# A change to a kernel

A Trainium2 kernel in Tile. Each change is traced through the code before it is run; then its result is given, and at the end why.

## The inputs

From the reference program:

~~~python
D_MODEL = 1024
BATCH = 1
SEQ = 256
DEPTH = 4
DEC_BATCH = 8
DEC_SEQ = 1
PAST_LEN = 2048
PAGE_SIZE = 128
N_MIXERS = 3
N_A = (DEPTH + 2) // 3
N_B = (DEPTH + 1) // 3
N_C = DEPTH // 3
CONV_A_W = 3
POOL_WINDOWS = (2, 4, 8, 16)
N_POOL_GROUPS = len(POOL_WINDOWS)
POOL_GROUP = D_MODEL // N_POOL_GROUPS
POOL_HIST = max(POOL_WINDOWS) - 1
CONV_C_W = 31
C_INNER = D_MODEL
MLP_HIDDEN = 4 * D_MODEL
EPS = 1e-6
kernel_name = "hybrid_conv_pool_conformer_decoder_step"
_first_inputs = setup_inputs
_narrow_inputs = setup_inputs
~~~

The reference program's inputs, by name, type and shape:

~~~text
x_prompt: float32 [1, 256, 1024]
x_sample: float32 [8, 1, 1024]
state_conv_a: float32 [2, 8, 2, 1024]
state_pool: float32 [1, 8, 15, 1024]
state_conv_c: float32 [1, 8, 30, 1024]
norm_mix_g: float32 [4, 1024]
norm_mlp_g: float32 [4, 1024]
norm_final_g: float32 [1024]
a_w_in: float32 [2, 1024, 3072]
a_conv_w: float32 [2, 3, 1024]
a_w_out: float32 [2, 1024, 1024]
b_w_group: float32 [1, 4, 256, 256]
b_scale: float32 [1, 1024]
c_w_pw1: float32 [1, 1024, 2048]
c_b_pw1: float32 [1, 2048]
c_conv_w: float32 [1, 31, 1024]
c_conv_b: float32 [1, 1024]
c_ln_g: float32 [1, 1024]
c_ln_b: float32 [1, 1024]
c_w_pw2: float32 [1, 1024, 1024]
c_b_pw2: float32 [1, 1024]
mlp_w1: float32 [4, 1024, 4096]
mlp_w2: float32 [4, 4096, 1024]
~~~

## The kernel

This version passes the check below. Parts that the changes do not touch are left out, as marked.

~~~python
from contextlib import ExitStack
import concourse.bass as bass
import concourse.tile as tile
from concourse import mybir
from concourse._compat import with_exitstack
from concourse.masks import make_identity
F32 = mybir.dt.float32
F32R = mybir.dt.float32r
AF = mybir.ActivationFunctionType
ALU = mybir.AluOpType
D = 1024
NB = D // 128
SEQ = 256
DB = 8
T = SEQ + DB
EPS = 1e-6
HID = 4096
RING = 5
STAGE = 3
EARLY = 10
@with_exitstack
def decoder_trunk(ctx: ExitStack, tc: tile.TileContext, i, o):
    nc = tc.nc
    P = 128
    const = ctx.enter_context(tc.tile_pool(name="const", bufs=1))
    wst = ctx.enter_context(tc.tile_pool(name="wst", bufs=STAGE))
    wsp = ctx.enter_context(tc.tile_pool(name="wsp", bufs=RING))
    act = ctx.enter_context(tc.tile_pool(name="act", bufs=1))
    tmp = ctx.enter_context(tc.tile_pool(name="tmp", bufs=2))
    io = ctx.enter_context(tc.tile_pool(name="io", bufs=2))
    pmm = ctx.enter_context(tc.tile_pool(name="pmm", bufs=6, space=bass.MemoryType.PSUM))
    pst = ctx.enter_context(tc.tile_pool(name="pst", bufs=1, space=bass.MemoryType.PSUM))
    ptp = ctx.enter_context(tc.tile_pool(name="ptp", bufs=1, space=bass.MemoryType.PSUM))
    ctx.enter_context(tc.manual_schedule())
    ident = const.tile([P, P], F32, name="ident")
    ones = const.tile([P, P], F32, name="ones")
    scratch = const.tile([P, 1], F32, name="scratch")
    def unit(w, r0, c0):
        return w[r0:r0 + 1024, c0:c0 + 256].rearrange("(k p) c -> p k c", p=P)
    units = []
    def mixer_units(layer):
        kind = layer % 3
        if kind == 0:
            w, wo = i["a_w_in"][layer // 3], i["a_w_out"][layer // 3]
            for j in range(4):
                for part in (1, 2, 0):
                    units.append(unit(w, 0, part * D + j * 256))
            for j in range(4):
                units.append(unit(wo, 0, j * 256))
        elif kind == 1:
            units.append(i["b_w_group"][0].rearrange("g (k p) e -> p (g k) e", p=P))
        else:
            for j in range(4):
                for part in (1, 0):
                    units.append(unit(i["c_w_pw1"][0], 0, part * D + j * 256))
            for j in range(4):
                units.append(unit(i["c_w_pw2"][0], 0, j * 256))
    def mlp_units(layer):
        for h in range(2):
            for j in range(8):
                units.append(unit(i["mlp_w1"][layer], 0, h * 2048 + j * 256))
            for j in range(4):
                for g in range(2):
                    units.append(unit(i["mlp_w2"][layer], h * 2048 + g * 1024, j * 256))
    for layer in range(4):
        mixer_units(layer)
# ... lines 67 to 74 left out
    def load_to(n):
        while nxt_load[0] < min(n, len(units)):
            u = nxt_load[0]
            t = wst.tile([P, 8, 256], F32, tag="wst", name="wst")
            if u == 0:
                nc.sync.dma_start(out=t[:, 0:4], in_=units[u][:, 0:4])
                load_xin(1)
                nc.sync.dma_start(out=t[:, 4:8], in_=units[u][:, 4:8])
            else:
                nc.sync.dma_start(out=t, in_=units[u])
            staged[u] = t
            nxt_load[0] += 1
    def split_to(n):
        while nxt_split[0] < min(n, len(units)):
            u = nxt_split[0]
            nxt_split[0] += 1
            background.extend((u, k) for k in range(0, 8, 2))
    def piece(u, k):
        if k == 0:
            load_to(u + STAGE)
            split[u] = (
                wsp.tile([P, 8, 256], F32R, tag="whi", name="whi"),
                wsp.tile([P, 8, 256], F32R, tag="wlo", name="wlo"),
# ... lines 98 to 103 left out
        if k == 6:
            staged.pop(u)
    def pump(n, more=True):
        n += min(n, max(0, len(background) - 4)) * more
        for _ in range(min(n, len(background))):
            piece(*background.pop(0))
    def next_unit(begun=False):
        u = taken[0]
        taken[0] += 1
        while background and background[0][0] <= u and not begun:
            piece(*background.pop(0))
        split.pop(u - 1, None)
        return split[u]
    def done_units():
        split_to(taken[0] + RING)
    tails = []
    def tick():
        while tails:
            tails.pop(0)()
    later = []
    lag = [0]
    def run_later(n):
        for _ in range(min(n, len(later))):
            later.pop(0)()
    def mm(ps, w, c, k, xh, xl, n, first, last):
        hi, lo = w
        s = slice(c * P, (c + 1) * P)
        nc.tensor.matmul(ps[:, :n], hi[:, k, s], xh[:, :n], start=first, stop=False)
        nc.tensor.matmul(ps[:, :n], hi[:, k, s], xl[:, :n], start=False, stop=False)
        nc.tensor.matmul(ps[:, :n], lo[:, k, s], xh[:, :n], start=False, stop=last)
    def psum():
        return pmm.tile([P, 512], F32, tag="mm", name="mm")
    nc.gpsimd.memset(ones, 1.0)
    make_identity(nc, ident)
    xin = wsp.tile([P, 2, D], F32, tag="whi", name="xin")
    early = wsp.tile([P, 2, D], F32, tag="wlo", name="early")
    xs, sta = early[:DB, 0], early[:32, 1]
    vrows = io.tile([P, 5, P], F32, tag="io", name="vrows")
    pv = const.tile([P, 424], F32, name="pv")
    def load_xin(h):
        s = slice(h * 512, (h + 1) * 512)
        nc.sync.dma_start(out=xin[:, :, s], in_=i["x_prompt"][0, :, s].rearrange("(b p) d -> p b d", p=P))
    def load_vec(slot, r0, v):
        nc.sync.dma_start(out=vrows[r0:r0 + v.shape[0], slot, :], in_=v)
    def rows(ap):
        return ap.rearrange("l (k p) -> (l k) p", p=P)
# ... lines 150 to 162 left out
    nc.sync.dma_start(out=sta, in_=i["state_conv_a"].rearrange("l b t d -> (l b t) d"))
    V0 = {"mix": 0, "acw": 32, "mlp": 80, "fin": 112, "bsc": 120, "bpw1": 128, "cb": 144, "lng": 152, "lnb": 160,
          "bpw2": 168, "ccw": 176}
    def col(name, k):
        c = V0[name] + k
        return pv[:, c:c + 1]
    def vectors(slots):
        ps, c0 = psum(), slots[0][2]
        for slot, n, c in slots:
            nc.tensor.transpose(ps[:, c - c0:c - c0 + n], vrows[0:n, slot, :], ident[:n, :n])
        nc.vector.tensor_copy(out=pv[:, c0:c + n], in_=ps[:, 0:c - c0 + n])
    xall = act.tile([P, NB, T], F32, name="xall")
    x = [xall[:, k, :] for k in range(NB)]
    xh = [act.tile([P, T + DB], F32R, name=f"xh{k}") for k in range(NB)]
    xl = [act.tile([P, T + DB], F32R, name=f"xl{k}") for k in range(NB)]
    acc = act.tile([P, T], F32, name="acc")
    r = act.tile([P, T], F32, name="r")
    r2 = act.tile([P, T], F32, name="r2")
    def split_x(src, g, h, l):
        if g is None:
            nc.scalar.copy(h, src)
            tails.append(
                lambda: nc.vector.tensor_tensor(out=l, in0=src, in1=h.bitcast(F32), op=ALU.subtract)
            )
        else:
            nc.scalar.activation(h, src, AF.Copy, scale=g)
            tails.append(
                lambda: nc.vector.scalar_tensor_tensor(
                    out=l, in0=src, scalar=g, in1=h.bitcast(F32), op0=ALU.mult, op1=ALU.subtract
                )
            )
    def add_square(k):
        if k == 0:
            nc.scalar.activation(acc, x[k], AF.Square)
        else:
            sq = tmp.tile([P, T], F32, tag="sq", name="sq")
            nc.scalar.activation(sq, x[k], AF.Square)
            nc.gpsimd.tensor_tensor(out=acc, in0=acc, in1=sq, op=ALU.add)
    def x_ready(k, g):
        split_x(x[k], g(k), xh[k][:, :T], xl[k][:, :T])
        add_square(k)
    def rsqrt(v, s, out):
        nc.scalar.activation(s, v, AF.Sqrt)
        nc.vector.reciprocal(out, s)
        nc.vector.tensor_tensor(out=s, in0=out, in1=out, op=ALU.mult)
        nc.vector.scalar_tensor_tensor(out=s, in0=s, scalar=-0.5, in1=v, op0=ALU.mult, op1=ALU.mult)
        nc.vector.scalar_tensor_tensor(out=out, in0=s, scalar=1.5, in1=out, op0=ALU.add, op1=ALU.mult)
    def mean(out, sums):
        nc.vector.tensor_scalar(out=out, in0=sums, scalar1=1.0 / D, scalar2=EPS, op0=ALU.mult, op1=ALU.add)
    def root_table():
        nc.scalar.activation(scratch, ones[:, 0:1], AF.Sqrt)
    def root_tiles(n):
        return (
            tmp.tile([P, n], F32, tag="rv", name="rv", bufs=1),
            tmp.tile([P, n], F32, tag="rs", name="rs", bufs=1),
        )
    def stat_chain():
        ss = pst.tile([P, T], F32, tag="st", name="st")
        nc.tensor.matmul(ss, ones, acc, start=True, stop=True)
        v, s = root_tiles(T)
        mean(v, ss)
        rsqrt(v, s, r)
    def opening_unit(uh, ul, parts=None):
        w = next_unit(parts is not None)
        pss = [psum(), psum()]
        for k in range(NB):
            if parts:
                parts(k)
            elif k == NB - 1:
                tick()
            for c in range(2):
                mm(pss[c], w, c, k, uh[k], ul[k], T, k == 0, k == NB - 1)
        done_units()
        return pss
    def behind(evac, c, ps, flush=False, splits=2):
        if len(later) > lag[0]:
            run_later(1)
        rest = evac(c, ps)
        if flush:
            rest()
            tick()
            pump(splits, False)
        else:
            pump(splits)
            tick()
            rest()
    def blocks(uh, ul, evac, flush=False):
        w = next_unit()
        for c in range(2):
            ps = psum()
            for k in range(NB):
                mm(ps, w, c, k, uh[k], ul[k], T, k == 0, k == NB - 1)
            if c == 1:
                done_units()
            behind(evac, c, ps, flush and c == 1)
    def ahead(uh, ul, between, within):
        w = next_unit()
        pss = [psum(), psum()]
        for c in range(2):
            for k in range(NB):
                if c == 1 and k == 2:
                    within()
                mm(pss[c], w, c, k, uh[k], ul[k], T, k == 0, k == NB - 1)
            if c == 0:
                between()
        done_units()
        return pss
    def opened(pss, evac):
        for c in range(2):
            behind(evac, c, pss[c])
    def wave(n, uh, ul, before, late=0, pss=None):
        ws = [next_unit() for _ in range(n)]
        pss = pss or [psum() for _ in range(2 * n)]
        for k in range(NB):
            before(k)
            for lows in (False, True):
                for j, ps in enumerate(pss):
                    (hi, lo), s = ws[j // 2], slice(j % 2 * P, (j % 2 + 1) * P)
                    if lows:
                        nc.tensor.matmul(ps[:, :T], hi[:, k, s], ul[k][:, :T], start=False, stop=k == NB - 1)
                    else:
                        nc.tensor.matmul(ps[:, :T], hi[:, k, s], uh[k][:, :T], start=k == 0, stop=False)
                        nc.tensor.matmul(ps[:, :T], lo[:, k, s], uh[k][:, :T], start=False, stop=False)
        for j in range(2 * n - late, 2 * n):
            pss.append(psum())
            for k in range(NB):
                mm(pss[j], ws[j // 2], j % 2, k, uh[k], ul[k], T, k == 0, k == NB - 1)
        done_units()
        return pss
    def load_x(k):
        ps = psum()
# ... lines 294 to 306 left out
    apre = [const.tile([P, NB, DB], F32, name=f"apre{l}") for l in range(2)]
    cpre = const.tile([P, NB, DB], F32, name="cpre")
    held = {}
    def prepare_a():
        st = sta
        ps = psum()
        for k in range(NB):
            nc.tensor.transpose(ps[:, k * 32:(k + 1) * 32], st[:, k * P:(k + 1) * P], ident[:32, :32])
        sa = tmp.tile([P, NB, 2, DB, 2], F32, tag="sa", name="sa", bufs=1)
        nc.vector.tensor_copy(out=sa.rearrange("p k l b t -> p (k l b t)"), in_=ps[:, :256])
        for l in range(2):
            part = tmp.tile([P, NB, DB], F32, tag="sp", name="sp", bufs=1)
# ... lines 319 to 323 left out
    def selector(name, n, skip, width):
        t = const.tile([n * width, n], F32, name=name)
        nc.gpsimd.memset(t, 1.0)
        nc.gpsimd.affine_select(
            out=t, in_=t, compare_op=ALU.is_ge, fill=0.0, base=-skip, pattern=[[-width, n]], channel_multiplier=1
        )
        nc.gpsimd.affine_select(
            out=t, in_=t, compare_op=ALU.is_ge, fill=0.0, base=width - 1, pattern=[[width, n]], channel_multiplier=-1
        )
        return t
    band = {}
    def pool_bands(g):
        if g == 0:
            band["steps"] = band_steps()
        band["steps"][g]()
    def band_steps():
        edge = const.tile([P, 15], F32, name="edge")
# ... lines 341 to 344 left out
        count = const.tile([P, 15], F32, name="count")
# ... lines 346 to 352 left out
        def build(g):
            win = 2 << g
            t = tmp.tile([P, T], F32, tag="sa", name="bnd", bufs=1)
# ... lines 356 to 376 left out
        def rounded(g):
            t = band[g]
            band[g] = act.tile([P, T], F32R, tag=f"gs{g}", name=f"band{g}")
            nc.scalar.copy(band[g], t)
        def step(g):
            def run():
                if g > 0:
                    rounded(g - 1)
                if g < 4:
                    build(g)
            return run
        return [step(g) for g in range(5)]
    def load_b():
        held["b"] = io.tile([120, D], F32, tag="io", name="stb")
        nc.sync.dma_start(out=held["b"], in_=i["state_pool"][0].rearrange("b t d -> (b t) d"))
        held["sel"] = [selector(f"selb{g}", DB, 16 - (2 << g), 15) for g in range(4)]
    def prepare_b():
        st, sel = held.pop("b"), held.pop("sel")
        ps = psum()
        for k in range(NB):
            nc.tensor.matmul(ps[:, k * DB:(k + 1) * DB], st[:, k * P:(k + 1) * P], sel[k // 2], start=True, stop=True)
        bpre = tmp.tile([P, NB, DB], F32, tag="sp", name="bpre", bufs=1)
        nc.vector.tensor_copy(out=bpre.rearrange("p k b -> p (k b)"), in_=ps[:, :64])
        for k in range(NB):
            split_x(bpre[:, k, :], None, xh[k][:, T:], xl[k][:, T:])
        tick()
    def load_c(h):
        if h == 0:
            held["w"] = io.tile([120, D], F32, tag="io", name="wrow")
            for b in range(4):
                nc.sync.dma_start(out=held["w"][30 * b:30 * b + 30, :], in_=i["c_conv_w"][0, 0:30, :])
            held["sel"] = selector("selc", 4, 0, 30)
        st = io.tile([120, D], F32, tag="io", name="stc")
        nc.sync.dma_start(out=st, in_=i["state_conv_c"][0, 4 * h:4 * h + 4].rearrange("b t d -> (b t) d"))
        held["c"] = st
    def prepare_c(h):
        st = held.pop("c")
        nc.gpsimd.tensor_tensor(out=st, in0=st, in1=held["w"], op=ALU.mult)
        def sums():
            ps = psum()
            for k in range(NB):
                nc.tensor.matmul(
                    ps[:, k * 4:(k + 1) * 4], st[:, k * P:(k + 1) * P], held["sel"], start=True, stop=True
                )
            nc.vector.tensor_copy(
                out=cpre[:, :, 4 * h:4 * h + 4], in_=ps[:, :32].rearrange("p (k b) -> p k b", k=NB)
            )
        later.append(sums)
    class RowsOut:
        def __init__(self, finish, scale=None):
            self.finish, self.scale = finish, scale
        def put(self, k, src):
            if k == 0:
                self.t = io.tile([P, D], F32, tag="io", name="rows")
            if k % 4 == 0:
                self.ps = ptp.tile([P, 512], F32, tag="tp", name="tp")
            c = (k % 4) * P
            nc.tensor.transpose(self.ps[:, c:c + P], src, ident)
            if k % 4 == 3:
                dst = self.t[:, (k - 3) * P:(k + 1) * P]
                if self.scale is None:
                    nc.scalar.copy(dst, self.ps)
                else:
                    nc.scalar.activation(dst, self.ps, AF.Copy, scale=self.scale)
            if k == NB - 1:
                self.finish(self.t)
    def add_x(k, ps, ready, bias=None):
        if bias is None:
            nc.vector.tensor_tensor(out=x[k], in0=ps[:, :T], in1=x[k], op=ALU.add)
        else:
            nc.vector.scalar_tensor_tensor(
                out=x[k], in0=ps[:, :T], scalar=bias, in1=x[k], op0=ALU.add, op1=ALU.add
            )
        return lambda: ready(k)
    def hidden(n):
        return (
            [act.tile([P, T], F32R, tag=f"uh{m}", name=f"uh{m}") for m in range(n)],
            [act.tile([P, T], F32R, tag=f"ul{m}", name=f"ul{m}") for m in range(n)],
        )
    def mixer_a(l, ready, parts=None, extra=None):
        uh, ul = hidden(NB)
        def finish(t):
            nc.gpsimd.dma_start(out=o["new_conv_a_prompt"][l, 0], in_=t[118:120, :])
            nc.gpsimd.dma_start(out=o["new_conv_a_sample"][l, :, 1, :], in_=t[120:128, :])
        out_rows = RowsOut(finish)
        cs, zs, chs = {}, {}, {}
        def evac_c(e, ps):
            t1 = tmp.tile([P, T], F32, tag="t1", name="t1")
            nc.vector.tensor_tensor(out=t1, in0=ps[:, :T], in1=r2, op=ALU.mult)
            cs[e] = t1
            return lambda: None
        def evac_h(e, ps):
            ch = tmp.tile([P, 2 + T], F32, tag="ch", name="ch", bufs=3)
            nc.gpsimd.memset(ch[:, 0:2], 0.0)
            nc.vector.tensor_tensor(out=ch[:, 2:2 + T], in0=ps[:, :T], in1=cs.pop(e), op=ALU.mult)
            z = tmp.tile([P, T], F32, tag="z", name="z")
            def more():
                for t in (1, 0):
                    nc.vector.scalar_tensor_tensor(
                        out=z[:, :SEQ], in0=ch[:, t:t + SEQ], scalar=col("acw", (l * 3 + t) * 8 + e),
                        in1=z[:, :SEQ], op0=ALU.mult, op1=ALU.add,
                    )
                nc.gpsimd.tensor_tensor(out=z[:, SEQ:], in0=z[:, SEQ:], in1=apre[l][:, e, :], op=ALU.add)
                nc.gpsimd.tensor_tensor(out=z, in0=z, in1=r, op=ALU.mult)
            def rest():
                nc.scalar.activation(z, ch[:, 2:2 + T], AF.Copy, scale=col("acw", (l * 3 + 2) * 8 + e))
                tails.append(more)
            zs[e] = z
            chs[e] = ch
            return rest
        def evac_b(e, ps):
            later.append(lambda ch=chs.pop(e): out_rows.put(e, ch[:, 2 + T - P:2 + T]))
            u = tmp.tile([P, T], F32, tag="u", name="u")
            nc.vector.tensor_tensor(out=u, in0=ps[:, :T], in1=zs.pop(e), op=ALU.mult)
            return lambda: split_x(u, None, uh[e], ul[e])
        def scales():
            stat_chain()
            nc.vector.tensor_tensor(out=r2, in0=r, in1=r, op=ALU.mult)
        for j in range(4):
            for part in (evac_c, evac_h, evac_b):
                ev = lambda c, ps: part(2 * j + c, ps)
                if j == 0 and part is evac_c:
                    pss = opening_unit(xh, xl, parts)
                    if not extra:
                        scales()
                        opened(pss, ev)
                elif j == 0 and part is evac_h and extra:
                    second = ahead(xh, xl, *extra)
                    scales()
                    pump(4, False)
                    for some, part_ in ((pss, evac_c), (second, evac_h)):
                        for c in range(2):
# ... lines 509 to 511 left out
                else:
                    blocks(xh, xl, ev, j == 3 and part is evac_b)
        pss = opening_unit(uh, ul)
        opened(pss, lambda c, ps: add_x(c, ps, ready))
        for j in range(1, 4):
            blocks(uh, ul, lambda c, ps: add_x(2 * j + c, ps, ready), j == 3)
    def mixer_b(g_mix, ready):
        wh, wl = next_unit()
        spans = [(0, 128), (112, 128), (224, 48)]
        y, yh, yl = {}, {}, {}
        def products(h):
            for b, (c0, n) in enumerate(spans):
                ps = y[h, b] = psum()
                for g in (2 * h, 2 * h + 1):
                    dst = ps[:n, (g % 2) * 256:(g % 2) * 256 + 256]
                    for k in (2 * g, 2 * g + 1):
                        a, al = xh[k][:, c0:c0 + n], xl[k][:, c0:c0 + n]
                        nc.tensor.matmul(dst, a, wh[:, k], start=k == 2 * g, stop=False)
                        nc.tensor.matmul(dst, a, wl[:, k], start=False, stop=False)
                        nc.tensor.matmul(dst, al, wh[:, k], start=False, stop=k == 2 * g + 1)
        ss = pst.tile([P, T], F32, tag="st", name="st")
        rb = const.tile([P, 4], F32, name="rb")
# ... lines 534 to 545 left out
        for k in range(NB):
            t = act.tile([P, P], F32, tag=f"u{'hl'[k % 2]}{12 + k // 2}", name=f"keep{k}")
            nc.gpsimd.tensor_tensor(out=t, in0=x[k][:, T - P:T], in1=g_mix(k).to_broadcast([P, P]), op=ALU.mult)
            keep.append(t)
        def rows_split(g):
            rest = []
            for b, (c0, n) in enumerate(spans):
                src = y[g // 2, b][:n, (g % 2) * 256:(g % 2) * 256 + 256]
                scale = rb[:n, (0, 1, 3)[b]:(0, 1, 3)[b] + 1]
                h = yh[g, b] = act.tile([P, 256], F32R, tag=f"uh{3 * g + b}", name=f"yh{3 * g + b}")[:n]
                l = yl[g, b] = act.tile([P, 256], F32R, tag=f"ul{3 * g + b}", name=f"yl{3 * g + b}")[:n]
# ... lines 557 to 567 left out
        maps = [(0, 128), (128, 112), (240, 24)]
        nxt = [psum() for _ in range(3)]
        def place(e, j):
            c0, n = maps[j]
            if e % 2 and j == 2:
                return nxt[2][:, T:T + 24] if e == 1 else pair[0][:, e * 24:e * 24 + 24]
            return pair[e // 2][:, e % 2 * T + c0:e % 2 * T + c0 + n]
        def pool(e, *js):
            g, c = divmod(e, 2)
            for j in js:
                c0, n = maps[j]
                rows_ = spans[j][1]
                for y_ in (yh, yl):
                    nc.tensor.matmul(
                        place(e, j), y_[g, j][:, c * P:(c + 1) * P], band[g][:rows_, c0:c0 + n],
                        start=y_ is yh, stop=y_ is yl,
                    )
        def pool_pair(g):
            pair[g] = (
                ptp.tile([P, 512], F32, tag="tp", name="tp") if g == 0
                else pst.tile([P, 512], F32, tag="st", name="st") if g == 1 else psum()
            )
            pool(2 * g, 0, 1, 2)
            pool(2 * g + 1, 0, 1)
        def cut(g):
            n = (2 << g) - 1
            for q in range(2):
                f = pair[g][:, q * T:q * T + n]
                nc.vector.tensor_tensor(out=f, in0=f, in1=band["count"][:, 0:n], op=ALU.mult)
        def put(e):
            ps = pair[e // 2]
            for c0, n, src in (
                ((0, T, ps[:, 0:T]),) if e % 2 == 0 else ((0, 240, ps[:, T:T + 240]), (240, 24, place(e, 2)))
            ):
                xe = x[e][:, c0:c0 + n]
                nc.vector.scalar_tensor_tensor(
                    out=xe, in0=src, scalar=col("bsc", e), in1=xe, op0=ALU.mult, op1=ALU.add
                )
            tick()
            ready(e)
        def put_pair(g):
            cut(g)
            put(2 * g)
            put(2 * g + 1)
# ... lines 612 to 620 left out
        def finish(t):
            nc.gpsimd.dma_start(out=o["new_pool_prompt"][0, 0], in_=t[105:120, :])
            nc.gpsimd.dma_start(out=o["new_pool_sample"][0, :, 14, :], in_=t[120:128, :])
# ... lines 624 to 629 left out
            if k in (2, 3):
                pool_pair(k)
                put_pair(k)
            if k == 4:
                tick()
            if k > 5:
                for e in range(4 * k - 24, 4 * k - 20):
                    out_rows.put(e, keep[e])
        return wave(2, xh, xl, before, 1, nxt)
    PE0 = 5
    wd = {}
    def prepare_taps():
        taps = pv[:, V0["ccw"]:V0["ccw"] + 248].rearrange("p (t e) -> p t e", e=8)[:, :, PE0:]
        n = NB - PE0
        wd["w"] = const.tile([P, 31, n, 2], F32, name="wd")
        h, l = (wd["w"][:, :, :, q:q + 1].rearrange("p t e o -> p t (e o)") for q in range(2))
        round_ = tmp.tile([P, 31, n], F32R, tag="sa", name="wdr", bufs=1)
        nc.scalar.copy(round_, taps)
        nc.scalar.copy(h, round_.bitcast(F32))
        nc.vector.tensor_tensor(out=l, in0=taps, in1=h, op=ALU.subtract)
    def add_bias():
        bias = pv[:, V0["cb"]:V0["cb"] + 8].rearrange("p (k o) -> p k o", o=1).to_broadcast([P, NB, DB])
        nc.gpsimd.tensor_tensor(out=cpre, in0=cpre, in1=bias, op=ALU.add)
    diags, made = {}, [0]
    taps = [(e, t) for e in range(PE0, NB) for t in range(31)]
    def diag_place(n):
        if n < EARLY:
            pool_, tag, bufs = (tmp, "ch", 3) if n < 3 else (act, f"dg{n}", 1)
            return pool_.tile([P, 2, P], F32R, tag=tag, name=f"diag{n}", bufs=bufs)
        return act.tile([P, 2, P], F32R, tag=diag_tag(n - EARLY), name=f"diag{n}")
    def diag_tag(n):
        if n < NB:
            return f"uh{NB + n}"
        n -= NB
        return f"u{'hl'[n % 2]}{n // 2 % 8}"
    def make_diag():
        n = made[0]
        if n == len(taps):
            return
        made[0] += 1
        e, t = taps[n]
        d = diag_place(n)
        w = wd["w"][:, t, e - PE0, :]
        if n >= 24 + EARLY and n % 5 in (1, 3):
            nc.gpsimd.tensor_tensor(
                out=d, in0=ident.rearrange("p (o c) -> p o c", o=1).to_broadcast([P, 2, P]),
                in1=w.rearrange("p (q o) -> p q o", o=1).to_broadcast([P, 2, P]), op=ALU.mult,
            )
        else:
            for q in range(2):
                nc.scalar.activation(d[:, q], ident, AF.Copy, scale=w[:, q:q + 1])
        diags[e, t] = d
    def early_diags(n):
        for _ in range(n):
            make_diag()
    def mixer_c(ready):
        lo_engine[0] = nc.gpsimd
        def finish(t):
            nc.gpsimd.dma_start(out=o["new_conv_c_prompt"][0, 0], in_=t[90:120, :])
            nc.gpsimd.dma_start(out=o["new_conv_c_sample"][0, :, 29, :], in_=t[120:128, :])
        out_rows = RowsOut(finish)
        run_later(len(later))
        lag[0] = 3
        dt = {}
        gb = [act.tile([P, 30 + T], F32, tag=f"ul{NB + e}", name=f"gb{e}") for e in range(NB)]
        zs = const.tile([P, NB, DB], F32, name="zs")
        zb, gh, gl, sg = {}, {}, {}, {}
        todo = {}
        last = [None]
        def z(e):
            return zb[e % 3][:, (e // 3) * SEQ:(e // 3 + 1) * SEQ] if e < PE0 else zb[e][:, :SEQ]
        def do_taps(n, even=False):
            for _ in range(n):
                free = [e for e in todo if todo[e]]
                if not free:
                    return
                others = [e for e in free if e != last[0]] or free
                e = max(others, key=lambda e: len(todo[e]) + (e == 3) * 3) if even and last[0] == 2 else min(others)
                last[0] = e
                t = todo[e].pop(0)
                nc.vector.scalar_tensor_tensor(
                    out=z(e), in0=gb[e][:, t:t + SEQ], scalar=col("ccw", t * 8 + e), in1=z(e),
                    op0=ALU.mult, op1=ALU.add,
                )
        def sample_sum(e):
            t1 = tmp.tile([P, DB], F32, tag="zs", name="zs1")
            nc.gpsimd.tensor_tensor(
                out=t1, in0=gb[e][:, 30 + SEQ:], in1=col("ccw", 30 * 8 + e).to_broadcast([P, DB]), op=ALU.mult
            )
            nc.gpsimd.tensor_tensor(out=zs[:, e, :], in0=t1, in1=cpre[:, e, :], op=ALU.add)
        def evac_g(e, ps):
            t1 = tmp.tile([P, T], F32, tag="t1", name="t1")
            nc.vector.tensor_tensor(out=t1, in0=ps[:, :T], in1=r, op=ALU.mult)
            sg[e] = tmp.tile([P, T], F32, tag="u", name="u")
            do_taps(5)
            return lambda: nc.scalar.activation(sg[e], t1, AF.Sigmoid, bias=col("bpw1", 8 + e))
        def evac_a(e, ps):
            t1 = tmp.tile([P, T], F32, tag="t1", name="t1")
            nc.vector.tensor_tensor(out=t1, in0=ps[:, :T], in1=r, op=ALU.mult)
            nc.gpsimd.memset(gb[e][:, 0:30], 0.0)
            nc.vector.scalar_tensor_tensor(
                out=gb[e][:, 30:], in0=t1, scalar=col("bpw1", e), in1=sg.pop(e), op0=ALU.add, op1=ALU.mult
            )
            later.append(lambda: out_rows.put(e, gb[e][:, 30 + T - P:]))
            def rest():
                if e < PE0:
                    if e < 3:
                        zb[e] = psum()
                    nc.scalar.activation(
                        z(e), gb[e][:, 30:30 + SEQ], AF.Identity, scale=col("ccw", 30 * 8 + e), bias=col("cb", e)
                    )
                    todo[e] = list(range(30))
                else:
                    gh[e] = act.tile([P, 30 + SEQ], F32R, tag=f"gs{2 * (e - PE0)}", name=f"gh{e}")
                    gl[e] = act.tile([P, 30 + SEQ], F32R, tag=f"gs{2 * (e - PE0) + 1}", name=f"gl{e}")
                    nc.scalar.copy(gh[e], gb[e][:, :30 + SEQ])
                    tails.append(
                        lambda: nc.vector.tensor_tensor(
                            out=gl[e], in0=gb[e][:, :30 + SEQ], in1=gh[e].bitcast(F32), op=ALU.subtract
                        )
                    )
                if e > 0:
                    for _ in range(4 if e < 4 else 3):
                        make_diag()
                sample_sum(e)
                do_taps(4)
            return rest
        for j in range(4):
            for part in (evac_g, evac_a):
                ev = lambda c, ps: part(2 * j + c, ps)
                if j == 0 and part is evac_g:
                    pss = opening_unit(xh, xl)
                    stat_chain()
                    opened(pss, ev)
                else:
                    blocks(xh, xl, ev)
        tick()
        def conv_step(e, t):
            if t == 0:
                zb[e] = psum()
            while (e, t) not in diags:
                make_diag()
            ps, d = zb[e], diags.pop((e, t))
            a, al = gh[e][:, t:t + SEQ], gl[e][:, t:t + SEQ]
            nc.tensor.matmul(ps[:, :SEQ], d[:, 0], a, start=t == 0, stop=False)
            nc.tensor.matmul(ps[:, :SEQ], d[:, 0], al, start=False, stop=False)
            nc.tensor.matmul(ps[:, :SEQ], d[:, 1], a, start=False, stop=t == 30)
            if made[0] - 16 <= (e - PE0) * 31 + t:
                make_diag()
        mu = tmp.tile([P, T], F32, tag="z", name="mu")
        some = 2
        def first_mean():
            for e in range(NB):
                dt[e] = act.tile([P, T], F32, tag=f"uh{NB + e}", name=f"d{e}")
            ss = pst.tile([P, T], F32, tag="st", name="st")
            for e in range(some):
                nc.scalar.copy(dt[e][:, :SEQ], z(e))
                nc.gpsimd.tensor_copy(out=dt[e][:, SEQ:], in_=zs[:, e, :])
            def means():
                ss = pst.tile([P, T], F32, tag="st", name="st")
                for e in range(some):
                    nc.tensor.matmul(ss, ones, dt[e], start=e == 0, stop=e == some - 1)
                return ss
            return means
        sums = {}
        def apart(e):
            if e in (3, 4, 7):
                bias = col("cb", e) if e >= PE0 else 0.0
                nc.vector.scalar_tensor_tensor(
                    out=dt[e][:, :SEQ], in0=z(e), scalar=bias, in1=mu[:, :SEQ], op0=ALU.add, op1=ALU.subtract
                )
            else:
                if e >= some:
                    bias = col("cb", e) if e >= PE0 else 0.0
                    nc.scalar.activation(dt[e][:, :SEQ], z(e), AF.Identity, bias=bias)
                nc.gpsimd.tensor_tensor(out=dt[e][:, :SEQ], in0=dt[e][:, :SEQ], in1=mu[:, :SEQ], op=ALU.subtract)
            nc.gpsimd.tensor_tensor(out=dt[e][:, SEQ:], in0=zs[:, e, :], in1=mu[:, SEQ:], op=ALU.subtract)
            sq = gb[e][:, :T]
            nc.scalar.activation(sq, dt[e], AF.Square)
            summing.append((e, sq))
        def add_sums():
            if not sums:
                sums["d"] = ptp.tile([P, 512], F32, tag="tp", name="tp")
                sums["q"] = pst.tile([P, T], F32, tag="st", name="st")
            e, sq = summing.pop(0)
            first, final = counted[0] == 0, counted[0] == NB - 1
            counted[0] += 1
            nc.tensor.matmul(sums["d"][:, :T], ones, dt[e], start=first, stop=final)
            nc.tensor.matmul(sums["q"], ones, sq, start=first, stop=final)
        summing, counted = [], [0]
        total, done = sum(len(v) for v in todo.values()), 0
        for n, (e, t) in enumerate(taps):
            conv_step(e, t)
            if n % 8 == 7:
                pump(1)
            if n >= 24 and n % 4 == 0:
                run_later(1)
            want = (total - 3) * (n + 1) // len(taps)
            do_taps(want - done, not (todo[0] or todo[1]))
            done = want
            if n == 84:
                root_table()
            if n == 52:
                means = first_mean()
            if n == 60:
                ss = means()
            if n == 66:
                nc.vector.tensor_scalar_mul(mu, ss, 1.0 / (P * some))
            for at, e in ((68, 0), (71, 1), (74, 5), (78, 6), (84, 2)):
                if n == at:
                    apart(e)
                if n == at + 8:
                    add_sums()
        run_later(NB)
        apart(3)
        do_taps(1)
        apart(7)
        do_taps(3)
        apart(4)
        for e in range(3):
            add_sums()
        pump(len(background))
        lo_engine[0] = nc.vector
        keep_clock(32)
        lag[0] = 0
        v, s = root_tiles(T)
        rz = tmp.tile([P, T], F32, tag="z", name="rz")
        m2 = tmp.tile([P, T], F32, tag="sq", name="m2")
        nc.vector.tensor_scalar_mul(mu, sums["d"][:, :T], 1.0 / D)
        nc.scalar.activation(m2, sums["d"][:, :T], AF.Square, scale=1.0 / D)
        mean(v, sums["q"])
        nc.vector.tensor_tensor(out=v, in0=v, in1=m2, op=ALU.subtract)
        rsqrt(v, s, rz)
        for e in range(NB):
            nc.gpsimd.tensor_tensor(out=dt[e], in0=dt[e], in1=mu, op=ALU.subtract)
        uh, ul = hidden(NB)
        st = {}
        def normed(e):
            nc.vector.tensor_tensor(out=dt[e], in0=dt[e], in1=rz, op=ALU.mult)
            s = tmp.tile([P, T], F32, tag="ch", name="sgm", bufs=3)
            nc.scalar.activation(s, dt[e], AF.Sigmoid, scale=col("lng", e), bias=col("lnb", e))
            y = gb[e][:, :T]
            if e == 0:
                nc.vector.tensor_scalar(
                    out=y, in0=dt[e], scalar1=col("lng", e), scalar2=col("lnb", e), op0=ALU.mult, op1=ALU.add
                )
            else:
                nc.scalar.activation(y, dt[e], AF.Identity, scale=col("lng", e), bias=col("lnb", e))
            st[e] = s
        def gated(e):
            s = st.pop(e)
            nc.vector.tensor_tensor(out=dt[e], in0=gb[e][:, :T], in1=s, op=ALU.mult)
            split_x(dt[e], None, uh[e], ul[e])
        def before(k):
            if k == 0:
                normed(0)
                gated(0)
                normed(1)
            if k + 2 < NB:
                normed(k + 2)
            tick()
            if k + 1 < NB:
                gated(k + 1)
        pss = wave(3, uh, ul, before)
        for e, ps in enumerate(pss):
            behind(lambda c, ps: add_x(c, ps, ready, col("bpw2", c)), e, ps, False, 0)
        blocks(uh, ul, lambda c, ps: add_x(6 + c, ps, ready, col("bpw2", 6 + c)), True)
    def mlp(ready, tasks={}, opening=None):
        for h in range(2):
            uh, ul = hidden(2 * NB)
            def evac(m, ps):
                t1 = tmp.tile([P, T], F32, tag="t1", name="t1")
                nc.vector.scalar_tensor_tensor(
                    out=t1, in0=ps[:, :T], scalar=0.0, in1=r, op0=ALU.max, op1=ALU.mult
                )
                def rest():
                    u = tmp.tile([P, T], F32, tag="u", name="u")
                    nc.scalar.activation(u, t1, AF.Square)
                    split_x(u, None, uh[m], ul[m])
                return rest
            j = 0
            while j < 8:
                for task in tasks.get((h, j), ()):
                    task()
                if h == 0 and j == 0:
                    pss = opening or opening_unit(xh, xl)
                    stat_chain()
                    for m, ps in enumerate(pss):
                        behind(evac, m, ps)
                    j += len(pss) // 2
                else:
                    blocks(xh, xl, lambda c, ps: evac(2 * j + c, ps))
                    j += 1
            def summed(e, ps):
                if h == 1:
                    return add_x(e, ps, ready)
                nc.vector.tensor_tensor(out=x[e], in0=ps[:, :T], in1=x[e], op=ALU.add)
                return lambda: None
            for j in range(4):
                ps2 = [psum(), psum()]
                for g in range(2):
                    w = next_unit()
                    for c in range(2):
                        for k in range(NB):
                            kk = g * NB + k
                            mm(ps2[c], w, c, k, uh[kk], ul[kk], T, kk == 0, kk == 15)
                        if c == 1:
                            done_units()
                        if g == 0:
                            behind(lambda c, ps: lambda: None, c, None)
                        else:
                            behind(summed, 2 * j + c, ps2[c], h == 1 and j == 3 and c == 1)
    def gains(name, layer):
        return lambda k: x_ready(k, lambda e: col(name, layer * 8 + e))
    def keep_clock(n, warm=None):
        warm = psum() if warm is None else warm
        for _ in range(n):
            nc.tensor.matmul(warm[:, 0:128], ones, ones, start=True, stop=True)
    root_table()
    keep_clock(7)
    vectors([(0, 32, 0)])
    split_to(RING)
    def next_piece():
        piece(*background.pop(0))
    for k in range(3):
        load_x(k)
# ... lines 956 to 976 left out
    def pass_states():
        nc.gpsimd.dma_start(out=o["new_conv_a_sample"][:, :, 0, :], in_=i["state_conv_a"][:, :, 1, :])
        nc.gpsimd.dma_start(out=o["new_pool_sample"][0, :, 0:14, :], in_=i["state_pool"][0, :, 1:15, :])
        nc.gpsimd.dma_start(out=o["new_conv_c_sample"][0, :, 0:29, :], in_=i["state_conv_c"][0, :, 1:30, :])
    def after_first():
        for k in (6, 7):
            next_piece()
            add_square(k)
    def in_second():
        vectors([(1, 96, 32), (2, 48, 128), (3, 128, 176), (4, 120, 304)])
        prepare_a()
        next_piece()
        next_piece()
    mixer_a(0, gains("mlp", 0), first_parts, (after_first, in_second))
    tasks = {(0, 1): [pass_states], (0, 2): [load_b], (1, 6): [prepare_b]}
    for g, at in enumerate(((0, 2), (0, 4), (0, 6), (1, 0), (1, 2))):
        tasks.setdefault(at, []).append(lambda g=g: pool_bands(g))
    mlp(gains("mix", 1), tasks)
    opening = mixer_b(lambda k: col("mix", 8 + k), gains("mlp", 1))
    mlp(
        gains("mix", 2),
        {(1, 0): [lambda: load_c(0)], (1, 3): [lambda: prepare_c(0)], (1, 5): [lambda: load_c(1), prepare_taps],
         (1, 6): [lambda: early_diags(5)],
         (1, 7): [lambda: early_diags(5), lambda: prepare_c(1), lambda: later.append(add_bias)]},
        opening,
    )
    mixer_c(gains("mlp", 2))
    mlp(gains("mix", 3))
    mixer_a(1, gains("mlp", 3))
    starts = [0, 128, T - P]
    back, ys = {}, []
    def to_rows(k):
        h, c = divmod(k, 4)
        if k == 0:
            ys.extend(io.tile([P, D], F32, tag="io", name=f"ys{b}") for b in range(2))
            ys.append(wst.tile([P, 2, D], F32, tag="wst", name="ys2")[:, 0])
        for b, c0 in enumerate(starts):
            if c == 0:
                back[h, b] = psum()
            nc.tensor.transpose(back[h, b][:, c * P:(c + 1) * P], x[k][:, c0:c0 + P], ident)
            if k == 3:
                nc.scalar.copy(ys[b][:, 0:512], back[h, b])
    last_square = tmp.tile([P, T], F32, tag="sq", name="sq")
    def last_ready(k):
        if k < NB - 1:
            add_square(k)
        else:
            nc.scalar.activation(last_square, x[k], AF.Square)
        nc.scalar.activation(x[k], x[k], AF.Copy, scale=col("fin", k))
        later.append(lambda: to_rows(k))
    mlp(last_ready)
    ss = pst.tile([P, T], F32, tag="st", name="st")
    for n, sq in enumerate((acc, last_square)):
        for b, c0 in enumerate(starts):
            c = n * 3 + b
            nc.tensor.matmul(ss[:, c:c + 1], sq[:, c0:c0 + P], ones[:, 0:1], start=True, stop=True)
    run_later(NB)
    rt = tmp.tile([P, 3], F32, tag="rt", name="rt", bufs=1)
# ... lines 1035 to 1050 left out
_INS = ['x_prompt', 'x_sample', 'state_conv_a', 'state_pool', 'state_conv_c', 'norm_mix_g', 'norm_mlp_g',
        'norm_final_g', 'a_w_in', 'a_conv_w', 'a_w_out', 'b_w_group', 'b_scale', 'c_w_pw1', 'c_b_pw1', 'c_conv_w',
        'c_conv_b', 'c_ln_g', 'c_ln_b', 'c_w_pw2', 'c_b_pw2', 'mlp_w1', 'mlp_w2']
_OUTS = [('y_prompt', (1, 256, 1024)), ('y_sample', (8, 1, 1024)), ('new_conv_a_prompt', (2, 1, 2, 1024)),
# ... lines 1055 to 1057 left out
def kernel(**inputs):
# ... lines 1059 to 1062 left out
    from concourse.bass_utils import run_bass_kernel_spmd as _run
    nc = _bacc.Bacc("TRN2", target_bir_lowering=False, num_devices=1)
    arrays, ins, outs = {}, {}, {}
    for name in _INS:
        a = _np.ascontiguousarray(inputs[name])
        arrays[f"in_{name}_dram"] = a
        ins[name] = nc.dram_tensor(f"in_{name}_dram", a.shape, _mybir.dt.from_np(a.dtype), kind="ExternalInput").ap()
    for name, shape in _OUTS:
        outs[name] = nc.dram_tensor(f"out_{name}_dram", shape, _mybir.dt.float32, kind="ExternalOutput").ap()
# ... lines 1072 to 1076 left out
~~~

## The check

Each version is built for the chip and then run in the instruction-level simulator with its race detector on. The run must end, and the outputs must be finite and agree with the reference within bounds. A version can fail by a data race, a semaphore race, a deadlock, NaN or inf, wrong values, a read of memory that it has not written, or a refusal by the build. The simulator fills memory that was never written with NaN and refuses most reads of bytes that still belong to an earlier tile. Tile gives a tile its slot at its first write; tiles of one tag take their slots in the order in which the code first writes them, while other ready work may be reordered; a deadlock over slots is found when the kernel is built.

## Change 1, to the kernel above

~~~diff
--- before.py
+++ after.py
@@ -17,7 +17,7 @@
 HID = 4096
 RING = 5
 STAGE = 3
-EARLY = 10
+EARLY = 8
 @with_exitstack
 def decoder_trunk(ctx: ExitStack, tc: tile.TileContext, i, o):
     nc = tc.nc
@@ -177,7 +177,6 @@
     xl = [act.tile([P, T + DB], F32R, name=f"xl{k}") for k in range(NB)]
     acc = act.tile([P, T], F32, name="acc")
     r = act.tile([P, T], F32, name="r")
-    r2 = act.tile([P, T], F32, name="r2")
     def split_x(src, g, h, l):
         if g is None:
             nc.scalar.copy(h, src)
@@ -455,6 +454,7 @@
         )
     def mixer_a(l, ready, parts=None, extra=None):
         uh, ul = hidden(NB)
+        r2 = act.tile([P, T], F32, tag="dg3", name="r2")
         def finish(t):
             nc.gpsimd.dma_start(out=o["new_conv_a_prompt"][l, 0], in_=t[118:120, :])
             nc.gpsimd.dma_start(out=o["new_conv_a_sample"][l, :, 1, :], in_=t[120:128, :])
@@ -636,22 +636,22 @@
                 for e in range(4 * k - 24, 4 * k - 20):
                     out_rows.put(e, keep[e])
         return wave(2, xh, xl, before, 1, nxt)
-    PE0 = 5
+    PE0, SHARE = 5, 10
+    taps = [(PE0 - 1, t) for t in range(SHARE)] + [(e, t) for e in range(PE0, NB) for t in range(31)]
     wd = {}
     def prepare_taps():
-        taps = pv[:, V0["ccw"]:V0["ccw"] + 248].rearrange("p (t e) -> p t e", e=8)[:, :, PE0:]
-        n = NB - PE0
+        cols = pv[:, V0["ccw"]:V0["ccw"] + 248].rearrange("p (t e) -> p t e", e=8)[:, :, PE0 - 1:]
+        n = NB - PE0 + 1
         wd["w"] = const.tile([P, 31, n, 2], F32, name="wd")
         h, l = (wd["w"][:, :, :, q:q + 1].rearrange("p t e o -> p t (e o)") for q in range(2))
         round_ = tmp.tile([P, 31, n], F32R, tag="sa", name="wdr", bufs=1)
-        nc.scalar.copy(round_, taps)
+        nc.scalar.copy(round_, cols)
         nc.scalar.copy(h, round_.bitcast(F32))
-        nc.vector.tensor_tensor(out=l, in0=taps, in1=h, op=ALU.subtract)
+        nc.vector.tensor_tensor(out=l, in0=cols, in1=h, op=ALU.subtract)
     def add_bias():
         bias = pv[:, V0["cb"]:V0["cb"] + 8].rearrange("p (k o) -> p k o", o=1).to_broadcast([P, NB, DB])
         nc.gpsimd.tensor_tensor(out=cpre, in0=cpre, in1=bias, op=ALU.add)
     diags, made = {}, [0]
-    taps = [(e, t) for e in range(PE0, NB) for t in range(31)]
     def diag_place(n):
         if n < EARLY:
             pool_, tag, bufs = (tmp, "ch", 3) if n < 3 else (act, f"dg{n}", 1)
@@ -669,7 +669,7 @@
         made[0] += 1
         e, t = taps[n]
         d = diag_place(n)
-        w = wd["w"][:, t, e - PE0, :]
+        w = wd["w"][:, t, e - PE0 + 1, :]
         if n >= 24 + EARLY and n % 5 in (1, 3):
             nc.gpsimd.tensor_tensor(
                 out=d, in0=ident.rearrange("p (o c) -> p o c", o=1).to_broadcast([P, 2, P]),
@@ -695,14 +695,16 @@
         zs = const.tile([P, NB, DB], F32, name="zs")
         zb, gh, gl, sg = {}, {}, {}, {}
         todo = {}
-        last = [None]
+        last, shared = [None], []
         def z(e):
-            return zb[e % 3][:, (e // 3) * SEQ:(e // 3 + 1) * SEQ] if e < PE0 else zb[e][:, :SEQ]
+            if e < PE0 - 1:
+                return zb[e % 3][:, (e // 3) * SEQ:(e // 3 + 1) * SEQ]
+            return zb[e][:, :SEQ] if e >= PE0 else zb[PE0][:, SEQ:]
         def do_taps(n, even=False):
-            for _ in range(n):
-                free = [e for e in todo if todo[e]]
+            for k in range(n):
+                free = [e for e in todo if todo[e] and (e < PE0 - 1 or shared)]
                 if not free:
-                    return
+                    return k
                 others = [e for e in free if e != last[0]] or free
                 e = max(others, key=lambda e: len(todo[e]) + (e == 3) * 3) if even and last[0] == 2 else min(others)
                 last[0] = e
@@ -711,6 +713,7 @@
                     out=z(e), in0=gb[e][:, t:t + SEQ], scalar=col("ccw", t * 8 + e), in1=z(e),
                     op0=ALU.mult, op1=ALU.add,
                 )
+            return n
         def sample_sum(e):
             t1 = tmp.tile([P, DB], F32, tag="zs", name="zs1")
             nc.gpsimd.tensor_tensor(
@@ -732,7 +735,7 @@
             )
             later.append(lambda: out_rows.put(e, gb[e][:, 30 + T - P:]))
             def rest():
-                if e < PE0:
+                if e < PE0 - 1:
                     if e < 3:
                         zb[e] = psum()
                     nc.scalar.activation(
@@ -740,8 +743,8 @@
                     )
                     todo[e] = list(range(30))
                 else:
-                    gh[e] = act.tile([P, 30 + SEQ], F32R, tag=f"gs{2 * (e - PE0)}", name=f"gh{e}")
-                    gl[e] = act.tile([P, 30 + SEQ], F32R, tag=f"gs{2 * (e - PE0) + 1}", name=f"gl{e}")
+                    gh[e] = act.tile([P, 30 + SEQ], F32R, tag=f"gs{2 * (NB - 1 - e)}", name=f"gh{e}")
+                    gl[e] = act.tile([P, 30 + SEQ], F32R, tag=f"gs{2 * (NB - 1 - e) + 1}", name=f"gl{e}")
                     nc.scalar.copy(gh[e], gb[e][:, :30 + SEQ])
                     tails.append(
                         lambda: nc.vector.tensor_tensor(
@@ -765,16 +768,17 @@
                     blocks(xh, xl, ev)
         tick()
         def conv_step(e, t):
-            if t == 0:
-                zb[e] = psum()
+            if t == 0 and e != PE0:
+                zb[max(e, PE0)] = psum()
             while (e, t) not in diags:
                 make_diag()
-            ps, d = zb[e], diags.pop((e, t))
+            out, d = z(e), diags.pop((e, t))
+            stop = t == (SHARE - 1 if e < PE0 else 30)
             a, al = gh[e][:, t:t + SEQ], gl[e][:, t:t + SEQ]
-            nc.tensor.matmul(ps[:, :SEQ], d[:, 0], a, start=t == 0, stop=False)
-            nc.tensor.matmul(ps[:, :SEQ], d[:, 0], al, start=False, stop=False)
-            nc.tensor.matmul(ps[:, :SEQ], d[:, 1], a, start=False, stop=t == 30)
-            if made[0] - 16 <= (e - PE0) * 31 + t:
+            nc.tensor.matmul(out, d[:, 0], a, start=t == 0, stop=False)
+            nc.tensor.matmul(out, d[:, 0], al, start=False, stop=False)
+            nc.tensor.matmul(out, d[:, 1], a, start=False, stop=stop)
+            if made[0] - 16 <= taps.index((e, t)):
                 make_diag()
         mu = tmp.tile([P, T], F32, tag="z", name="mu")
         some = 2
@@ -794,7 +798,7 @@
         sums = {}
         def apart(e):
             if e in (3, 4, 7):
-                bias = col("cb", e) if e >= PE0 else 0.0
+                bias = col("cb", e) if e >= PE0 - 1 else 0.0
                 nc.vector.scalar_tensor_tensor(
                     out=dt[e][:, :SEQ], in0=z(e), scalar=bias, in1=mu[:, :SEQ], op0=ALU.add, op1=ALU.subtract
                 )
@@ -817,16 +821,19 @@
             nc.tensor.matmul(sums["d"][:, :T], ones, dt[e], start=first, stop=final)
             nc.tensor.matmul(sums["q"], ones, sq, start=first, stop=final)
         summing, counted = [], [0]
+        todo[PE0 - 1] = list(range(SHARE, 31))
         total, done = sum(len(v) for v in todo.values()), 0
         for n, (e, t) in enumerate(taps):
             conv_step(e, t)
+            if (e, t) == (PE0, 30):
+                shared.append(True)
+            n -= SHARE
             if n % 8 == 7:
                 pump(1)
             if n >= 24 and n % 4 == 0:
                 run_later(1)
-            want = (total - 3) * (n + 1) // len(taps)
-            do_taps(want - done, not (todo[0] or todo[1]))
-            done = want
+            want = (total - 3) * (n + 1 + SHARE) // len(taps)
+            done += do_taps(want - done, not (todo[0] or todo[1]))
             if n == 84:
                 root_table()
             if n == 52:
@@ -844,7 +851,7 @@
         apart(3)
         do_taps(1)
         apart(7)
-        do_taps(3)
+        do_taps(total)
         apart(4)
         for e in range(3):
             add_sums()
@@ -996,8 +1003,8 @@
     mlp(
         gains("mix", 2),
         {(1, 0): [lambda: load_c(0)], (1, 3): [lambda: prepare_c(0)], (1, 5): [lambda: load_c(1), prepare_taps],
-         (1, 6): [lambda: early_diags(5)],
-         (1, 7): [lambda: early_diags(5), lambda: prepare_c(1), lambda: later.append(add_bias)]},
+         (1, 6): [lambda: early_diags(EARLY // 2)],
+         (1, 7): [lambda: early_diags(EARLY // 2), lambda: prepare_c(1), lambda: later.append(add_bias)]},
         opening,
     )
     mixer_c(gains("mlp", 2))
~~~

### Trace

1. The hunks in order.
 - `EARLY` goes 10 to 8: tags `dg8` and `dg9` vanish and `diag_tag` indices shift.
 - `r2` leaves its own slot for tag `dg3`, made inside `mixer_a`.
 - `SHARE = 10`; `taps` gets ten entries (4, 0..9) in front, 103 in all; `wd["w"]` has 4 columns, index `e - PE0 + 1`.
 - `z(4)` moves from `zb[1][:, 256:]` to `zb[5][:, 256:]`; `do_taps` skips e=4 until `shared` and returns a count.
 - `evac_a` gives e=4 a `gh`/`gl`; the `gs` tags become `2*(7-e)` and the next, so gs0..gs7.
 - `conv_step` writes `z(e)`; `apart` adds the bias for e=4; `todo[4] = range(10,31)`; `n -= SHARE`; the last `do_taps(3)` becomes `do_taps(total)`; `early_diags` runs 4 and 4.

2. `r2` in `dg3`. Is it written before it is read, and does the slot come free? `scales()` writes it before the first `evac_c`, in both calls of `mixer_a`. The order of first writes is r2 (layer 0), diagonal 3 (last MLP half of layer 1), r2 (layer 3). The layer 0 reads lie in `evac_c`, and diagonal 3 is read at tap 3 of the conv, each earlier than the next owner. The slot takes the larger size, 1056 bytes against 1024. No printed line outside `mixer_a` names `r2`.

3. Space per partition. Gone: r2 1056, dg8 and dg9 2048. Added: gs6 and gs7 at 286*4 = 1144 each, 2288; wd 992-744 = 248; dg3 grows 32. The net is about -536, so space shrinks. `round_` is 496 bytes in tag `sa`, which already holds 1056.

4. Diagonals. `cols` starts at column 4 and has 4 columns, so e=4 maps to 0 and e=7 to 3, which matches `e - PE0 + 1`. Early ones are n=0..7: n=0..2 in `ch` (three buffers), 3..7 in dg3..dg7. Evacuation then makes 4 for e=1,2,3 and 3 for e=4..7, 24 more, so `made` is 32. They take uh8..uh15 and the sixteen uh/ul 0..7 slots. At position 16, `made[0] - 16 <= 16` makes n=32, index 24, slot of index 8, which is n=16, whose matmuls were just issued. At 17 the same holds for n=33, and at position 86 n=102 is the last; beyond it `make_diag` returns at `n == len(taps)`. The uh8..uh15 diagonals are consumed by position 15, before `first_mean` reuses those tags at position 62. No slot cycle appears.

5. PSUM. `pmm` has six buffers: zb[0..2], then zb[5] at tap (4,0) through `zb[max(e, PE0)]`, then zb[6] and zb[7]. At (5,0) the test `e != PE0` keeps the same tile, as wanted. During the conv nothing else calls `psum()`: `prepare_c` sums were flushed in the MLP before it, and row outputs use `ptp`. The next `psum()`, in `keep_clock(32)`, follows every `apart`.

6. Does the `start` of (5,0) spoil z(4) in the same bank? The group of e=4 closes at t=9, `SHARE - 1`, before (5,0). By the Trainium skill's PSUM page, the first matmul clears the written bits over the bank and leaves the data alone. No later matmul adds to columns 256..511, so the ten-tap sum stays. VectorE then adds to it by reading and writing the data itself, which does not use the bits.

7. Can VectorE touch that bank while TensorE writes it? `shared` is appended only after (5,30), at position 40, and until then `free` leaves out e=4. Later `apart(5)` reads columns 0..255 on ScalarE while VectorE works on 256..511; Tile orders same-bank accesses of two engines within one tensor. Closed by that tracking on `zb[5]`.

8. Values of e=4. Taps 0..9 come from `gh`, `gl` and diagonals; taps 10..30 come from `todo[4]`; together 31, none twice. The bias formerly came from the Identity activation; `apart(4)` now uses `col("cb", 4)`. For e=3 the activation still adds it and the bias is 0.0. Samples use `zs`, untouched. The `gl[4]` tail runs in a later `tick()`, at the latest the one before `conv_step`.

9. Are z(0) and z(1) finished at `first_mean`, z(2) at its `apart`, z(3) right after the loop? Run `do_taps` by hand. Evacuation: a0 takes four of 0, leaving 26. With a1, order 1,0,1,0 leaves 24 and 28. g2, g3 leave 19 and 23; a2, a3 leave 15 and 19; g4, g5 leave 10 and 14; a4, a5 leave 6 and 10; g6, g7 leave 1 and 5. a6 takes 1,0,1,2, and a7 takes 1,2,1,2. Left: 0, 1, 27, 30, with `last` 2. So total = 58+21 = 79.

10. The loop: `want = 76*(position+1)//103`. Position 0 gives 0; position 1 gives 1, and that tap finishes e=1. Through position 39 want is 29; the other 28 alternate 2,3, leaving 13 and 16, with `last` 3. No call returns short.

11. From position 40, 47 taps remain. Each time `last` is 3 or 4 and todo[2] is not empty, `min` takes 2; after a 2, `max` compares len3+3 with len4, starting 19 against 21. Thirteen such pairs choose 4,4,3,4,3,4,3,4,3,4,3,4,3: seven of e=4, six of e=3. Left: todo[2] 0, todo[3] 10, todo[4] 14. The last 21 alternate 4,3,...,4: eleven and ten. Left: todo[3] 0, todo[4] 3. So `apart(3)` sees a finished z(3). e=2 finishes at tap 54, while `apart(2)` at n=84, position 94, follows want = 76*95//103 = 70. The last three taps of e=4 go in `do_taps(1)` and `do_taps(total)`, before `apart(4)`.

12. Shifted `n`. It runs -10..92, so 52, 60, 66, 68 to 92 all fire. Block 5 ends at n=30 and block 6 at n=61, before `apart(5)` at 74 and `apart(6)` at 78. `add_sums` runs five times in the loop (76, 79, 82, 86, 92) and three after, eight in all, so `stop` closes. `run_later` keeps its place relative to `sums["d"]` in `ptp`. Python's modulo makes n=-9 and n=-1 equal 7, so `pump(1)` fires twice more; the units queued were bounded by `done_units` after the earlier matmuls, so their ring slots have owners already issued. The tail of `piece` is left out but unchanged.

13. The `gs` tags: bands 0..3 belong to layer 1's mixer and end with its matmuls; e=7 takes gs0/gs1 and e=6 gs2/gs3 later. In the printed lines gs6 and gs7 have no other owner. `z(4)` as operand is legal: VectorE has one PSUM tensor input, and TensorE writes 256 fp32 columns inside one bank.

14. Weighing: no fault was found. The riskiest new access is VectorE accumulating in `zb[5][:, SEQ:]` beside e=5's group; `shared.append(True)` after (5,30), with the closed group at t=9, settles it. The tightest count, todo[3] being exactly 0 at `apart(3)`, comes out right. The forecast is a pass.

Verdict before the run: it passes the check (chance of passing: 92 in 100).

### Result

The version passed the check.

## Why change 1 passed

A near version deadlocked:

~~~text
DeadlockException: Deadlock detected!
Tile wst_6135 (needed by I-6136, InstDMACopy from kernel.py::84) is waiting for a slot of tag 'wst' (without tag= or offset=, a tile's tag is its name) of pool 'wst' (bufs=3); all of that tag's slots are held by wst_5864, wst_5945, wst_6034.
Tile diag8_6055 (needed by I-6056, InstActivation from kernel.py::680) is waiting for a slot of tag 'uh8' of pool 'act' (bufs=1); all of that tag's slots are held by uh8_5461.
If the tiles on a line above must be live at the same time, raise bufs= for their tag or give some of them another tag.
  line 1079, in kernel: with _tile.TileContext(nc) as tc:
~~~

From that version to this one:

~~~diff
--- before.py
+++ after.py
@@ -702,8 +702,8 @@
             return zb[e][:, :SEQ] if e >= PE0 else zb[PE0][:, SEQ:]
         def do_taps(n, even=False):
-            for _ in range(n):
+            for k in range(n):
                 free = [e for e in todo if todo[e] and (e < PE0 - 1 or shared)]
                 if not free:
-                    return
+                    return k
                 others = [e for e in free if e != last[0]] or free
                 e = max(others, key=lambda e: len(todo[e]) + (e == 3) * 3) if even and last[0] == 2 else min(others)
@@ -714,4 +714,5 @@
                     op0=ALU.mult, op1=ALU.add,
                 )
+            return n
         def sample_sum(e):
             t1 = tmp.tile([P, DB], F32, tag="zs", name="zs1")
@@ -833,6 +834,5 @@
                 run_later(1)
             want = (total - 3) * (n + 1 + SHARE) // len(taps)
-            do_taps(want - done, not (todo[0] or todo[1]))
-            done = want
+            done += do_taps(want - done, not (todo[0] or todo[1]))
             if n == 84:
                 root_table()
@@ -852,5 +852,5 @@
         do_taps(1)
         apart(7)
-        do_taps(3)
+        do_taps(total)
         apart(4)
         for e in range(3):
@@ -1004,6 +1004,6 @@
         gains("mix", 2),
         {(1, 0): [lambda: load_c(0)], (1, 3): [lambda: prepare_c(0)], (1, 5): [lambda: load_c(1), prepare_taps],
-         (1, 6): [lambda: early_diags(5)],
-         (1, 7): [lambda: early_diags(5), lambda: prepare_c(1), lambda: later.append(add_bias)]},
+         (1, 6): [lambda: early_diags(EARLY // 2)],
+         (1, 7): [lambda: early_diags(EARLY // 2), lambda: prepare_c(1), lambda: later.append(add_bias)]},
         opening,
     )
~~~

The easiest place to break was the count of diagonals made inside the MLP before `mixer_c`. `diag_place` gives slots outside the `uh` and `ul` tags (`ch` and `dg3` to `dg7`) only for `n < EARLY`; n=8 goes to `diag_tag(0)`, which is `uh8`. The second half of that MLP owns `uh8`: `evac` writes it at j=4, and the second-matrix matmuls read it after j=7.

The near version kept `early_diags(5)` twice with `EARLY = 8`. The task at (1, 7) therefore made n=5..9, two too many. The message shows the tile `diag8_6055`, needed by an activation, waiting for `uh8` held by `uh8_5461`. Likely cycle: that activation stands ahead of the ScalarE work for m=14 and 15, and `tc.manual_schedule()` holds that engine to the written order. The last reads of `uh8` come after matmuls needing those blocks. The `wst` line is likely the weight load stalled behind the same cycle.

The passing version makes `EARLY // 2` twice, 4+4=8, so n=8 is first made in `evac_a`, after the MLP's reads. The rule, from code and message: under `manual_schedule()`, a tile that takes over a tag with `bufs=1` must not be queued ahead of work that the old owner's last read needs.

The other differing hunks change no order here: no loop call returns short, and the final two e=4 taps fit in either three or `total`.

The trace in hindsight. Step 4 decided it: early diagonals are n=0..7 in `ch` and dg3..dg7, and step 1 gives the 4 and 4 calls. It did not say who holds `uh8` during the MLP or why a ninth early diagonal would lock, and step 14 ranked the PSUM sharing as riskiest, so the real risk was closed only in part. Recounted and right: 32 diagonals before the conv, net about -536 bytes, total 79, 13 and 16 taps left at position 39, then 0 and 3. The pass settles step 6's retained ten-tap sum and step 7's bank ordering in the simulator; no chip run is shown. Step 12's ring claim leaned on the partly unseen `piece`, and step 13's on printed `gs` owners only.

To carry over. When a constant limits how many tiles get slots apart from a shared tag, recount every caller that makes those tiles early, and check that the first one past the limit is queued only after the shared tag's old owner can be fully read.
